# A change to a kernel

A Trainium2 kernel in raw Bass. Each change is traced through the code before it is run; then its result is given, and at the end why.

## The inputs

From the reference program:

~~~python
D_MODEL = 1024
BATCH = 1
SEQ = 256
DEPTH = 1
CHUNK = 64
N_PREV_CHUNKS = 8
BAND = N_PREV_CHUNKS + 1
D_MIX = D_MODEL
HEAD_DIM = 64
ATTN_WIDTH = D_MIX // 2
N_ATTN_HEADS = ATTN_WIDTH // HEAD_DIM
CONV_WIDTH = D_MIX // 4
CONV_K = 3
POOL_WIDTH = D_MIX - ATTN_WIDTH - CONV_WIDTH
POOL_WINDOWS = (2, 4, 8, 16)
N_POOL_GROUPS = len(POOL_WINDOWS)
POOL_GROUP = POOL_WIDTH // N_POOL_GROUPS
REL_CLIP = 128
D_IN = 3 * ATTN_WIDTH + 3 * CONV_WIDTH + POOL_WIDTH
D_FF = 4 * D_MODEL
EPS = 1e-6
NEG_INF = -1e30
DEPTH_2 = 2
MEM_DIM = D_MODEL // 4
MEM_HEADS = MEM_DIM // HEAD_DIM
MEM_LEN = 256
FOX_DIM = D_MODEL - MEM_DIM
FOX_HEADS = FOX_DIM // HEAD_DIM
CONV_DIM = D_MODEL - MEM_DIM
CONV_WIDTH_2 = 31
Q_BLOCK = 128
D_FF_2 = ((8 * D_MODEL // 3 + 127) // 128) * 128
N_EXPERTS = 8
TOP_K = 2
EXPERT_FF = 7 * D_MODEL // 2
EXPERT_BLOCK = 128
N_FOX = (DEPTH_2 + 1) // 2
N_CONV = DEPTH_2 // 2
NEG_INF_2 = -1e30
_drawn_inputs = setup_inputs
def setup_inputs(seed=0):
    out = dict(first_inputs(seed))
    for name, value in second_inputs(seed + 1).items():
        if name != "x":
            out[name + "_2"] = value
    return out
def setup_inputs(seed=0):
    import zlib
    import numpy as np
    out = dict(_drawn_inputs(seed))
    spreads = {}
    factors = {'q_norm_g': 6.065,
     'k_norm_g': 6.351,
     'rel_bias': 5.111,
     'norm_mix_2': 8.0,
     'norm_mem_2': 8.0,
     'norm_ffn_2': 5.003,
     'g_mq_2': 8.0,
     'g_mk_2': 8.0,
     'fox_g_q_2': 8.0,
     'fox_g_k_2': 8.0,
     'conv_b_in_2': 8.0,
     'conv_dw_b_2': 31.204,
     'conv_ln_g_2': 41.022,
     'conv_ln_b_2': 64.0}
    for name, (base, spread) in spreads.items():
        noise = np.random.default_rng([zlib.crc32(name.encode()), seed]).standard_normal(out[name].shape)
        drawn = base * np.exp(spread * noise) if base else spread * noise
        out[name] = __import__('jax').numpy.asarray(drawn.astype(out[name].dtype))
    for name, factor in factors.items():
        out[name] = (out[name] * factor).astype(out[name].dtype)
    return out
~~~

## The kernel

This version passes the check below. Parts that the changes do not touch are left out, as marked.

~~~python
from contextlib import ExitStack
import concourse.bass as bass
from concourse import mybir
F32 = mybir.dt.float32
F32R = mybir.dt.float32r
I32 = mybir.dt.int32
U32 = mybir.dt.uint32
ALU = mybir.AluOpType
ACT = mybir.ActivationFunctionType
AX_X = mybir.AxisListType.X
P = 128
D = 1024
KT = D // P
S = 256
NB = S // P
HD = 64
# ... lines 17 to 20 left out
REL_HEADS = 8
FOX_HEADS = 12
# ... lines 23 to 26 left out
CONV_TILES = 6
PE_TAPS = 16
N_DIAG = 12
N_EXPERTS = 8
# ... lines 31 to 86 left out
def block_kernel(nc, a, out):
# ... lines 88 to 149 left out
    with ctx:
        def sb(name, shape, dt=F32, stack=ctx):
            return stack.enter_context(nc.sbuf_tensor(name, shape, dt))
        def sem(name):
            return ctx.enter_context(nc.semaphore(name))
        x = sb("x", [P, NB, D])
        raw = sb("raw", [P, NRAW, GRAN])
        w_hi = sb("w_hi", [P, NSPLIT, GRAN], F32R)
        w_lo = sb("w_lo", [P, NSPLIT, GRAN], F32R)
# ... lines 159 to 165 stand in the diff
        ms = sb("ms", [P, 8, NB])
        rstd = sb("rstd", [P, 8, NB])
        mhalf = sb("mhalf", [P, NB * FOX_HEADS])
# ... lines 169 to 175 stand in the diff
        kT = sb("kT", [P, 8, S], stack=mixers)
        sc = sb("sc", [P, 2, NB, S], stack=mixers)
        pr = sb("pr", [P, 2, NB, S], stack=mixers)
        pT = sb("pT", [P, 2, NB * S], stack=mixers)
        nmax = sb("nmax", [P, 2, NB], stack=mixers)
        psumr = sb("psumr", [P, 4, NB], stack=mixers)
        rinv = sb("rinv", [P, 4, NB], stack=mixers)
        qss = sb("qss", [P, 3, NB * FOX_HEADS], stack=mixers)
        layer = ExitStack()
        proj0 = sb("proj0", [P, NB, 2560], stack=layer)
        relT = sb("relT", [P, REL_HEADS, 384], stack=layer)
        rel_row = sb("rel_row", [REL_HEADS, REL_LEN + 1], stack=layer)
        gbT, gcT = qT[:, 4:6, :], qT[:, 6:8, :]
        hiT, mT = kT[:, 4:6, :], kT[:, 6:8, :]
        zT = sb("zT", [P, 2, S + 2], stack=layer)
        uT = sb("uT", [P, 2, S + 16], stack=layer)
        win = sb("win", [P, 2, 2, S + 16], stack=layer)
        invcnt = sb("invcnt", [P, 2, S], stack=layer)
        yT = sb("yT", [P, 2, S], stack=layer)
        cw = sb("cw", [P, 2, CONV_K], stack=layer)
        pscale = sb("pscale", [P, 2], stack=layer)
        pool_w = sb("pool_w", [P, 2, P], stack=layer)
        layer.close()
# ... lines 199 to 205 stand in the diff
        lf_lo = sb("lf_lo", [P, NB, FOX_HEADS], F32R, stack=layer)
        negtri_r = sb("negtri_r", [P, NB, S], F32R, stack=layer)
        negc = sb("negc", [P, NB, FOX_HEADS], stack=layer)
        layer.close()
        layer = ExitStack()
        proj2 = sb("proj2", [P, NB, 1792], stack=layer)
        sig = qT[:, 0:2, :]
        glu = sb("glu", [P, CONV_TILES, S + DW_K - 1], stack=layer)
        kvm2 = sb("kvm2", [P, NB, 512], stack=layer)
        dwy = sb("dwy", [P, CONV_TILES, S], stack=layer)
        dwq = sb("dwq", [P, CONV_TILES, S], stack=layer)
        diag = dwq[:].rearrange("p k s -> p (k s)").rearrange("p (n c) -> p n c", c=P)
        stat = sb("stat", [P, 3, S], stack=layer)
        cb_in = sb("cb_in", [P, 2 * CONV_TILES], stack=layer)
        dw = sb("dw", [P, CONV_TILES, DW_K], stack=layer)
        dwb = sb("dwb", [P, CONV_TILES], stack=layer)
# ... lines 222 to 265 left out
        bank = [ctx.enter_context(nc.psum_tensor(f"bank{i}", [P, 512], F32)) for i in range(8)]
        rel_rows_dram = nc.dram_tensor("rel_rows_dram", (REL_HEADS, REL_LEN + 1), F32, kind="Internal").ap()
        rel_band_dram = nc.dram_tensor("rel_band_dram", (REL_HEADS, P, 384), F32, kind="Internal").ap()
        x_in = [sem(f"x_in{h}") for h in range(2)]
        raw_in = [sem(f"raw_in{i}") for i in range(NRAW)]
        hi_made, lo_made, w_used = sem("hi_made"), sem("lo_made"), sem("w_used")
        start_in, mem_in, const_in, early_in, l1_in, l2_in, moe_in = (
# ... lines 273 to 279 stand in the diff
        j_act, j_dve, x_upd = sem("j_act"), sem("j_dve"), sem("x_upd")
        sq_made, qss_made, qroot_made, qk_made = (sem(n) for n in ("sq_made", "qss_made", "qroot_made", "qk_made"))
        s_psum, s_sb, s_max, s_exp = sem("s_psum"), sem("s_sb"), sem("s_max"), sem("s_exp")
# ... lines 283 to 290 stand in the diff
        ln_hi, ln_lo = sem("ln_hi"), sem("ln_lo")
        z_made, zhi_made, zlo_made, gap_made, router_hi_made, router_lo_made, r_sb, rt_psum, r_psum, g_exp, ch_made, rk_psum, items_made = (
            sem(n) for n in ("z_made", "zhi_made", "zlo_made", "gap_made", "router_hi_made", "router_lo_made", "r_sb", "rt_psum", "r_psum", "g_exp", "ch_made", "rk_psum", "items_made"))
        pickg_zero, pickg_made, pick_made, y_act, y_dve, sc_psum = sem("pickg_zero"), sem("pickg_made"), sem("pick_made"), sem("y_act"), sem("y_dve"), sem("sc_psum")
        act_own, dve_own, pool_own = sem("act_own"), sem("dve_own"), sem("pool_own")
        out_done = sem("out_done")
# ... lines 297 to 304 left out
        CHUNK_STEP = {c: c - 1 + (c >= PICKG_CHUNK) + 2 * (c > GATHER_CHUNK) for c in range(1, MOE_CHUNKS + 1)}
        PICKG_STEP, GATHER_STEP = PICKG_CHUNK - 1, GATHER_CHUNK + 1
        TA, TD, TM = act_steps(len(tkinds)), dve_steps(len(tkinds)), len(tkinds)
        def plain_jobs(j):
            return sum(not o for o in is_out_job[:j + 1])
# ... lines 310 to 316 stand in the diff
                (lng[:], a["conv_ln_g_2"]), (lnb[:], a["conv_ln_b_2"])],
            moe=[(router[:], a["moe_router_2"][0].rearrange("(t p) e -> p t e", p=P)),
                 (gain_b[:], bass.AP(a["norm_ffn_2"].tensor, D, [[0, P], [1, D]]))],
        )
        HEADS0 = [(0, h // 2, h // 2, h % 2 * HD, proj0, 1024 + h * HD, h) for h in range(REL_HEADS)]
        HEADS1 = [(1, h // 2, h // 2, h % 2 * HD, proj1, 2 * FOXW + h * HD, h) for h in range(FOX_HEADS)]
        HEADS1 += [(None, 6 + h // 2, 6 + h // 2, h % 2 * HD, kvm1, 256 + h * HD, h) for h in range(MEM_HEADS)]
        HEADS2 = [(None, 6 + h // 2, 6 + h // 2, h % 2 * HD, kvm2, 256 + h * HD, h) for h in range(MEM_HEADS)]
        def keys(kind, b):
            return S if kind is None else (b + 1) * P
        def pt_at(kind, b, kt):
            return (kt * NB + b if kind is None else kt + b) * P
        MQ1, MQ2 = 3 * FOXW + FOX_HEADS, 1536
# ... lines 330 to 336 left out
        def _(sp):
            sp.dma_start(ident[:], a["c_ident"]).then_inc(start_in, 16)
# ... lines 339 to 385 left out
        def _(pool):
            pool.memset(pool_w[:], 0.0).then_inc(pool_zero, 1)
            own = [1]
            pool.memset(mhalf[:], -0.5).then_inc(pool_own, 1)
            def roots(mean, sums, count, width, done):
                own[0] += 1
                pool.tensor_scalar(mean, sums, 1.0 / count, EPS, ALU.mult, ALU.add).then_inc(pool_own, 1)
# ... lines 393 to 416 left out
            pool.wait_ge(moe_in, 16 * len(LOADS["moe"]))
            for h in range(2):
                pool.wait_ge(x_upd, at_x["nffn1"] - 2 + 2 * h)
                part = slice(h * 512, (h + 1) * 512)
                for b in range(NB):
                    pool.tensor_tensor(zrow[:, b, part], x[:, b, part], gain_b[:, part], ALU.mult).then_inc(z_made, 1)
# ... lines 423 to 427 left out
        def _(pe):
            def tstep(t, sources, base=None):
# ... lines 430 to 436 left out
                for k, src in enumerate(sources):
                    mm = pe.transpose(b[:, k * P:(k + 1) * P], src, ident[:])
                mm.then_inc(t_psum, 1)
            def parts3(outs, hi, lo, wh, wl, start, stop):
# ... lines 441 to 443 left out
                for o, h in zip(outs, wh):
                    mm = pe.matmul(o, lo, h, start=False, stop=stop)
                return mm
            def across(g, n, lhs, kt0, outs, first, last, middle=None):
                slot = g % NSPLIT
                for kk in range(4):
# ... lines 450 to 453 left out
                    for b, o in enumerate(outs):
                        mm = parts3([o], lhs(0, kt0 + kk, b), lhs(1, kt0 + kk, b), [wh], [wl],
                                    first and kk == 0, last and kk == 3)
                mm.then_inc(w_used, 1)
            def down(g, lhs, kt0, outs, first, last):
                slot = g % NSPLIT
                for kk in range(2):
                    wh = [w_hi[:, slot, kk * D + h * 512:kk * D + (h + 1) * 512] for h in range(2)]
                    wl = [w_lo[:, slot, kk * D + h * 512:kk * D + (h + 1) * 512] for h in range(2)]
                    for b, o in enumerate(outs):
                        mm = parts3(o, lhs(0, kt0 + kk, b), lhs(1, kt0 + kk, b), wh, wl,
                                    first and kk == 0, last and kk == 1)
                mm.then_inc(w_used, 1)
# ... lines 467 to 519 left out
            def cols_t(t, src, cols):
                tstep(t, [src[:, b, c:c + P] for c in cols for b in range(NB)])
            def heads(first, todo, between=None):
                for i in range(len(todo) + 2):
                    if i < len(todo):
                        h = first + i
                        kind, qt, kt_, r = todo[i][:4]
                        if i >= 2:
                            pe.wait_ge(s_exp, NB * (h - 1))
# ... lines 529 to 538 stand in the diff
                        kind = todo[i - 1][0]
                        if i - 1 >= 2:
                            pe.wait_ge(p_sb, h - 1)
                        for b in range(NB):
                            pe.wait_ge(s_exp, NB * h + b + 1)
                            for kt in range(keys(kind, b) // P):
                                at_col = pt_at(kind, b, kt)
                                mm = pe.transpose(bank[2 + (i - 1) % 2][:, at_col:at_col + P],
                                                  pr[:, (i - 1) % 2, b, kt * P:(kt + 1) * P], ident[:])
                        mm.then_inc(p_psum, 1)
                    if i >= 2:
                        h = first + i - 2
                        kind, v, vc = todo[i - 2][0], *todo[i - 2][4:6]
# ... lines 552 to 554 left out
                        for b in range(NB):
                            tiles = keys(kind, b) // P
                            for kt in range(tiles):
                                at_col = pt_at(kind, b, kt)
                                mm = pe.matmul(bank[4 + (i - 2) % 2][:, b * HD:(b + 1) * HD],
                                               pT[:, (i - 2) % 2, at_col:at_col + P],
                                               v[:, kt, vc:vc + HD], start=kt == 0, stop=kt == tiles - 1)
                        mm.then_inc(o_psum, 1)
                    if between is not None:
# ... lines 564 to 570 left out
            pe.wait_ge(j_dve, plain_jobs(at["in0"]["j"] + 4))
            for k in range(4):
                cols_t(t + k, proj0, [1536 + 256 * k, 1536 + 256 * k + P])
            pe.wait_ge(qk_made, 2)
            t = at["qk0"]["t"]
# ... lines 576 to 582 stand in the diff
            for k in range(2):
                mm = pe.matmul(bank[0][:, k * S:(k + 1) * S], pool_w[:, k, :], mT[:, k, :], start=True, stop=True)
            mm.then_inc(pool_psum, 1)
            pe.wait_ge(o_sb, 2 * (at["heads0"]["h"] + REL_HEADS))
            for k in range(2):
# ... lines 588 to 633 left out
            pe.wait_ge(lf_made, 1)
            for b in range(NB):
                for s in range(b + 1):
                    mm = pe.matmul(bank[4][:, b * FOX_HEADS:(b + 1) * FOX_HEADS],
                                   negtri[:, s, b * P:(b + 1) * P], lf[:, 3, s, :], start=s == 0, stop=s == b)
            mm.then_inc(c_psum, 1)
            pe.wait_ge(lf_lo_made, 1)
            for k in range(FOX_HEADS // 2):
# ... lines 642 to 647 stand in the diff
                    for s in range(NB):
                        for part in (lf_hi, lf_lo):
                            mm = pe.matmul(bk[:, hh * S:(hh + 1) * S], bcast(part[:, s, 2 * k + hh], P), negtri_r[:, s, :],
                                           start=s == 0 and part is lf_hi, stop=s == 1 and part is lf_lo)
                mm.then_inc(dec_psum, 1)
            t = at["qk1"]["t"]
            pe.wait_ge(qk_made, 4)
            for k in range(6):
# ... lines 656 to 661 stand in the diff
                    cols_t(at["qk1"]["t"] + 6, proj1, [MQ1, MQ1 + P])
                    cols_t(at["qk1"]["t"] + 7, kvm1, [0, P])
                if i == 7:
                    pe.wait_ge(t_act, act_steps(at["qk1"]["t"] + 7))
            heads(at["heads1"]["h"], HEADS1, beside_heads1)
# ... lines 667 to 715 left out
            def taps(k):
                if k >= 2:
                    pe.wait_ge(dw_acc, k - 1)
                for i in range(PE_TAPS):
                    pe.wait_ge(diag_made, k * PE_TAPS + i + 1)
                    mm = pe.matmul(bank[6 + k % 2][:, 0:S], diag[:, (k * PE_TAPS + i) % N_DIAG, :], glu[:, k, i:i + S],
                                   start=i == 0, stop=i == PE_TAPS - 1)
                    mm.then_inc(tap_used, 1)
# ... lines 724 to 732 left out
            for k in range(4, CONV_TILES):
                mm = channel_mean(k)
            mm.then_inc(mu_psum, 1)
            cols_t(at["mix2"]["t"], mix, [768, 768 + P])
            for k in range(CONV_TILES):
                pe.wait_ge(sqc_made, k + 1)
                mm = pe.matmul(bank[1][:, 0:S], onesm[:], dwq[:, k, :], start=k == 0, stop=k == CONV_TILES - 1)
            mm.then_inc(var_psum, 1)
# ... lines 741 to 746 left out
            for half in range(2):
# ... lines 748 to 750 left out
                for kt in range(4 * half, 4 * half + 4):
                    hi, lo = (a_at(part, "nffn1", kt)[:, 0, :] for part in (a_hi, a_lo))
                    for n, (w, tile) in enumerate(((router_hi, hi), (router_lo, hi), (router_hi, lo))):
                        mm = pe.matmul(bank[4][0:N_EXPERTS, 0:S], w[:, kt, :], tile,
                                       start=kt == 0 and n == 0, stop=kt == KT - 1 and n == 2)
            mm.then_inc(r_psum, 1)
            pe.wait_ge(r_sb, 1)
            for b in range(NB):
                mm = pe.transpose(bank[5][:, b * N_EXPERTS:(b + 1) * N_EXPERTS], logit_t[:, b * P:(b + 1) * P],
                                  ident[0:N_EXPERTS, 0:N_EXPERTS])
            mm.then_inc(rt_psum, 1)
# ... lines 762 to 766 left out
            for s in range(NB):
                mm = pe.matmul(bank[4][:, 16:24], negtri[:, 0, P:S], chosen[:, s, :], start=s == 0, stop=s == 1)
            mm.then_inc(rk_psum, 1)
# ... lines 770 to 772 left out
            def gather(k, dst):
                for kk in range(4):
                    kt = 4 * k + kk
                    for b in range(NB):
                        for part in (z_hi, z_lo):
                            mm = pe.matmul(dst[:, kk * P:(kk + 1) * P], part[:, b, kt * P:(kt + 1) * P], pick[:, b, :],
                                           start=b == 0 and part is z_hi, stop=b == NB - 1 and part is z_lo)
                mm.then_inc(t_psum, 1)
# ... lines 781 to 792 left out
            with pe.Fori(0, items) as i:
# ... lines 794 to 797 left out
                def chunk_t(c):
                    pe.wait_ge(h_made, i * MOE_CHUNKS + (HM + c))
                    t_free(CHUNK_STEP[c])
                    for kt in range(4):
                        mm = pe.transpose(bank[6 + (TM + CHUNK_STEP[c]) % 2][:, kt * P:(kt + 1) * P],
                                          mf_sb[:, (c - 1) % 2, 1, kt * P:(kt + 1) * P], ident[:])
                    mm.then_inc(t_psum, 1)
                pe.wait_ge(t_dve, i * MOE_TSTEPS + (TD + 2))
                for c in range(MOE_CHUNKS + 1):
# ... lines 807 to 821 left out
                    if c == PICKG_CHUNK:
                        pe.wait_ge(pickg_made, i + 1)
                        t_free(PICKG_STEP)
                        for b in range(NB):
                            mm = pe.transpose(bank[6 + (TM + PICKG_STEP) % 2][:, b * P:(b + 1) * P], pickg[:, b, :], ident[:])
                        mm.then_inc(t_psum, 1)
# ... lines 828 to 851 left out
        def _(act):
# ... lines 853 to 855 left out
            def chained(ins):
                own[0] += 1
                ins.then_inc(act_own, 1)
                act.wait_ge(act_own, own[0])
            def hi(g):
# ... lines 861 to 864 left out
                act.activation(w_hi[:, g % NSPLIT, 0:n], raw_at(g, n), ACT.Copy).then_inc(hi_made, 1)
# ... lines 866 to 871 left out
            def t_hi(t, dst, scales=(1.0, 1.0)):
                act.wait_ge(t_psum, t + 1)
                src = bank[6 + t % 2]
                if scales[0] == 1.0:
                    act.activation(dst, src[:].rearrange("p (k s) -> p k s", k=2), ACT.Copy).then_inc(t_act, 1)
                else:
                    act.activation(dst[:, 0, :], src[:, 0:S], ACT.Copy, scale=scales[0])
                    act.activation(dst[:, 1, :], src[:, S:2 * S], ACT.Copy, scale=scales[1]).then_inc(t_act, 1)
# ... lines 880 to 904 left out
            def mem_out(stage, name, n, m, dst):
# ... lines 906 to 912 left out
                act.activation(dst, bank[4][:], ACT.Copy, scale=rstd[:, m, 0:1]).then_inc(kv_act, 1)
                squares(n, x, squares_ff)
                act.wait_ge(rstd_made, n + 1)
            def copy_out(j, g_end, dst, n):
                act.wait_ge(w_used, g_end + 1)
                act.activation(dst, bank[2 * (j % 2)][:, 0:dst.shape[-1]], ACT.Copy, scale=rstd[:, n, 0:1]).then_inc(j_act, 1)
            def exps(first, todo, before=None):
                for i in range(len(todo) + 1):
# ... lines 921 to 923 left out
                    if i < len(todo):
# ... lines 925 to 928 left out
                        for b in range(NB):
                            act.wait_ge(s_max, NB * h + (NB if todo[i][0] is None else b + 1))
# ... lines 931 to 934 left out
                    if i >= 1:
# ... lines 936 to 939 left out
                        act.activation(pT[:, (i - 1) % 2, 0:n], bank[2 + (i - 1) % 2][:, 0:n], ACT.Copy).then_inc(p_sb, 1)
# ... lines 941 to 945 left out
            def t_copy(t, dst, gain=None):
                act.wait_ge(t_psum, t + 1)
                src = bank[6 + t % 2][:].rearrange("p (k s) -> p k s", k=2)
                if gain is None:
                    act.activation(dst, src, ACT.Copy).then_inc(t_act, 1)
                else:
                    act.activation(dst, src, ACT.Copy, scale=hcol[:, gain:gain + 1]).then_inc(t_act, 1)
            act.wait_ge(start_in, 32)
            for dst, src in LOADS["const"]:
                act.dma_start(dst, src).then_inc(const_in, 16)
# ... lines 956 to 963 left out
            act.wait_ge(pool_zero, 1)
# ... lines 965 to 968 left out
            for k in range(5):
# ... lines 970 to 975 left out
                if k == 2:
                    act.wait_ge(rel_out, 16)
                    act.dma_start(rel_band_dram,
                                  bass.AP(rel_rows_dram.tensor, P - 1, [[REL_LEN + 1, REL_HEADS], [-1, P], [1, 384]]))\
                        .then_inc(rel_band, 16)
# ... lines 981 to 989 stand in the diff
                    square_heads(proj0, 0, REL_HEADS)
                if k == 2:
                    act.wait_ge(qss_made, 1)
                    square_heads(proj0, 512, REL_HEADS)
            t = at["conv0"]["t"]
# ... lines 995 to 1003 left out
            act.activation(a_at(a_hi, "mix0", 4, 2), yT[:], ACT.Copy).then_inc(cp_hi, 1)
            act.wait_ge(pool_psum, 1)
            act.activation(a_at(a_hi, "mix0", 6)[:, 0, :], bank[0][:, 0:S], ACT.Copy, scale=pscale[:, 0:1])
            act.activation(a_at(a_hi, "mix0", 7)[:, 0, :], bank[0][:, S:2 * S], ACT.Copy, scale=pscale[:, 1:2]).then_inc(cp_hi, 1)
# ... lines 1008 to 1035 left out
            for k, (c0, n) in enumerate(FOX_JOBS):
# ... lines 1037 to 1039 left out
                if k == 1:
                    act.wait_ge(lf_x, 1)
                    chained(act.activation(lf[:, 1], lf[:, 1], ACT.Exp, scale=-1.0))
                    act.activation(lf[:, 2], lf[:, 1], ACT.Ln, bias=1.0).then_inc(lf_ln, 1)
                if k == 2:
                    act.wait_ge(j_act, plain_jobs(at["in1"]["j"] + 2))
                    act.wait_ge(j_dve, plain_jobs(at["in1"]["j"] + 2))
                    square_heads(proj1, 0, FOX_HEADS)
                if k == 3:
                    act.activation(negtri_r[:], negtri[:], ACT.Copy)
                    act.wait_ge(lf_made, 1)
                    act.activation(lf_hi[:], lf[:, 3], ACT.Copy).then_inc(lf_hi_made, 1)
                if k == 4:
                    act.wait_ge(j_act, plain_jobs(at["in1"]["j"] + 4))
                    act.wait_ge(j_dve, plain_jobs(at["in1"]["j"] + 4))
                    square_heads(proj1, FOXW, FOX_HEADS)
                if k == 6:
                    act.wait_ge(kv_act, 1)
                    act.wait_ge(kv_dve, 1)
# ... lines 1059 to 1065 stand in the diff
            square_heads(proj1, MQ1, MEM_HEADS, FOXW)
            t = at["qk1"]["t"]
            for k in range(6):
                t_copy(t + k, (qT, kT)[k // 3][:, 2 * (k % 3):2 * (k % 3) + 2, :], (GFQ, GFK)[k // 3])
            def beside_heads1(i):
# ... lines 1071 to 1114 left out
            act.wait_ge(l2_in, 16 * len(LOADS["l2"]))
# ... lines 1116 to 1127 left out
            def diagonals(k):
                for i in range(PE_TAPS):
# ... lines 1130 to 1132 left out
                    act.activation(diag[:, n % N_DIAG, :], ident[:], ACT.Copy, scale=dw[:, k, i:i + 1]).then_inc(diag_made, 1)
# ... lines 1134 to 1143 left out
            for k in range(CONV_TILES):
# ... lines 1145 to 1147 left out
                if k % 2 == 1:
                    act.wait_ge(silu2, k + 1)
                    act.activation(a_at(a_hi, "mix2", k - 1, 2), dwq[:, k - 1:k + 1, :], ACT.Copy).then_inc(ln_hi, 1)
# ... lines 1151 to 1153 left out
            act.wait_ge(moe_in, 16 * len(LOADS["moe"]))
            act.activation(router_hi[:], router[:], ACT.Copy).then_inc(router_hi_made, 1)
# ... lines 1156 to 1158 left out
            for b in range(NB):
                act.activation(z_hi[:, b, :], zrow[:, b, :], ACT.Copy, scale=rstd[:, NFFN1, b:b + 1]).then_inc(zhi_made, 1)
# ... lines 1161 to 1166 left out
            def y_out():
                act.activation(y_sb[:, 0:512], bank[0][:], ACT.Copy).then_inc(y_act, 1)
# ... lines 1169 to 1173 left out
            with act.Fori(0, items) as i:
                def e_hi(k):
# ... lines 1176 to 1178 left out
                    act.activation(w_hi[:, g % NSPLIT, :], raw_at(g, GRAN), ACT.Copy).then_inc(hi_made, 1)
# ... lines 1180 to 1187 left out
                for c in range(MOE_CHUNKS + 1):
# ... lines 1189 to 1191 left out
                    if c == PICKG_CHUNK:
                        step_in(PICKG_STEP)
                        act.activation(pickgT[:, 0:P], bank[6 + (TM + PICKG_STEP) % 2][:, 0:P], ACT.Copy).then_inc(t_act, 1)
# ... lines 1195 to 1214 left out
        def _(dve):
            own = [0]
            done = [0]
            def chained(ins):
                own[0] += 1
                ins.then_inc(dve_own, 1)
                dve.wait_ge(dve_own, own[0])
            def lo(g):
                dve.wait_ge(hi_made, g + 1)
                n = n_el(g)
                dve.tensor_tensor(w_lo[:, g % NSPLIT, 0:n], raw_at(g, n), w_hi[:, g % NSPLIT, 0:n].bitcast(F32),
                                  ALU.subtract).then_inc(lo_made, 1)
            def lo_to(g):
# ... lines 1228 to 1233 stand in the diff
                if scales[0] == 1.0:
                    dve.tensor_tensor(dst, src[:].rearrange("p (k s) -> p k s", k=2), hi_part.bitcast(F32),
                                      ALU.subtract).then_inc(t_dve, 1)
                else:
                    for k in range(2):
                        ins = dve.scalar_tensor_tensor(dst[:, k, :], src[:, k * S:(k + 1) * S], scales[k],
                                                       hi_part[:, k, :].bitcast(F32), ALU.mult, ALU.subtract)
# ... lines 1241 to 1256 left out
            def add_out(stage, name, n):
                for k in range(2):
# ... lines 1259 to 1261 left out
                    for b in range(NB):
                        xs = x[:, b, k * 512:(k + 1) * 512]
                        dve.tensor_tensor(xs, xs, bank[2 * (j % 2) + b][:], ALU.add).then_inc(x_upd, 1)
                    norm_lo(name, n, k)
                dve.wait_ge(rstd_made, n + 1)
            def add_acc(stage, name, n, m, dst):
# ... lines 1268 to 1270 left out
                for h in range(2):
                    for b in range(NB):
                        xs = x[:, b, h * 512:(h + 1) * 512]
                        dve.tensor_tensor(xs, xs, bank[2 * b + h][:], ALU.add).then_inc(x_upd, 1)
# ... lines 1275 to 1288 left out
            def scale_heads(q, src, c0, nh):
                dve.wait_ge(qroot_made, q + 1)
                for b in range(NB):
                    v = src[:, b, c0:c0 + nh * HD].rearrange("p (h d) -> p h d", d=HD)
                    ins = dve.tensor_tensor(v, v, bcast(qss[:, 2, b * nh:(b + 1) * nh], HD), ALU.mult)
                ins.then_inc(qk_made, 1)
            def softmax_sides(first, todo, mixcol, between=None):
                for i in range(len(todo) + 2):
                    if i < len(todo):
                        h = first + i
                        kind, hh = todo[i][0], todo[i][6]
# ... lines 1300 to 1303 left out
                        if kind == 0:
                            for b in range(NB):
                                c0, n = P * (1 - b), keys(kind, b)
                                dve.tensor_tensor(sc[:, i % 2, b, 0:n], src[:, b, 0:n], relT[:, hh, c0:c0 + n], ALU.add)\
                                    .then_inc(s_sb, 1)
                            src = sc[:, i % 2, :, :]
                        elif kind == 1:
# ... lines 1311 to 1317 stand in the diff
                        else:
                            for b in range(NB):
                                dve.wait_ge(s_sb, NB * h + b + 1)
                                dve.tensor_reduce(nmax[:, i % 2, b:b + 1], src[:, b, 0:keys(kind, b)], AX_X, ALU.max,
                                                  negate=True).then_inc(s_max, 1)
                    if i >= 2:
                        h, k = first + i - 2, (i - 2) % 2
                        dve.wait_ge(s_exp, NB * (h + 1))
                        chained(dve.reciprocal(rinv[:, (i - 2) % 4, :], psumr[:, (i - 2) % 4, :]))
# ... lines 1327 to 1331 left out
                    if between is not None:
# ... lines 1333 to 1341 left out
            for k in range(5):
# ... lines 1343 to 1345 left out
                if k == 0:
                    dve.wait_ge(const_in, 16 * len(LOADS["const"]))
                    for i in (GQ0, GFQ, GMQ0, GMQ1):
                        ins = dve.tensor_scalar(hcol[:, i:i + 1], hcol[:, i:i + 1], HD ** -0.5, None, ALU.mult)
                    chained(ins)
# ... lines 1351 to 1353 left out
                if k == 1:
                    sum_heads(0, REL_HEADS)
                if k == 2:
                    scale_heads(0, proj0, 0, REL_HEADS)
                    sum_heads(1, REL_HEADS)
# ... lines 1359 to 1364 stand in the diff
            def conv_tap(i):
                if i == 0:
                    chained(dve.tensor_tensor(zT[:, :, CONV_K - 1:], gcT, hiT, ALU.mult))
                for k in range(2):
                    z = zT[:, k, i:i + S]
                    if i == 0:
                        ins = dve.tensor_scalar(yT[:, k, :], z, cw[:, k, 0:1], None, ALU.mult)
                    else:
                        ins = dve.scalar_tensor_tensor(yT[:, k, :], z, cw[:, k, i:i + 1], yT[:, k, :], ALU.mult, ALU.add)
                chained(ins)
                if i == CONV_K - 1:
                    dve.tensor_tensor(yT[:], yT[:], gbT, ALU.mult).then_inc(y_made, 1)
            def pool_window(n):
# ... lines 1378 to 1385 left out
                if n == len(POOL_WINDOWS) - 1:
                    dve.tensor_tensor(mT, mT, uT[:, :, 16:], ALU.subtract).then_inc(m_made, 1)
# ... lines 1388 to 1395 left out
            dve.tensor_tensor(a_at(a_lo, "mix0", 4, 2), yT[:], a_at(a_hi, "mix0", 4, 2).bitcast(F32), ALU.subtract).then_inc(cp_lo, 1)
            dve.wait_ge(cp_hi, 2)
            for k in range(2):
                ins = dve.scalar_tensor_tensor(a_at(a_lo, "mix0", 6 + k)[:, 0, :], bank[0][:, k * S:(k + 1) * S], pscale[:, k:k + 1],
# ... lines 1400 to 1416 left out
            for k, (c0, n) in enumerate(FOX_JOBS):
# ... lines 1418 to 1420 left out
                if k == 0:
# ... lines 1422 to 1424 left out
                    for b in range(NB):
                        ins = dve.tensor_tensor(lf[:, 0, b, :], proj1[:, b, c0:c0 + n], fb[:], ALU.add)
                    chained(ins)
                    dve.scalar_tensor_tensor(lf[:, 1], lf[:, 0], -1.0, lf[:, 0], ALU.mult, ALU.max).then_inc(lf_x, 1)
                if k == 2:
                    dve.wait_ge(lf_ln, 1)
                    dve.scalar_tensor_tensor(lf[:, 3], lf[:, 0], 0.0, lf[:, 2], ALU.min, ALU.subtract).then_inc(lf_made, 1)
                if k == 3:
                    sum_heads(2, FOX_HEADS)
                if k == 4:
                    dve.wait_ge(lf_hi_made, 1)
                    dve.tensor_tensor(lf_lo[:], lf[:, 3], lf_hi[:].bitcast(F32), ALU.subtract).then_inc(lf_lo_made, 1)
                    scale_heads(2, proj1, 0, FOX_HEADS)
                    sum_heads(3, FOX_HEADS)
                if k == 6:
                    scale_heads(3, proj1, FOXW, FOX_HEADS)
                    sum_heads(4, MEM_HEADS)
                if k == 7:
# ... lines 1443 to 1448 stand in the diff
                    sum_heads(5, MEM_HEADS, FOXW)
                if i == 1:
                    scale_heads(5, proj1, MQ1, MEM_HEADS)
            softmax_sides(at["heads1"]["h"], HEADS1, 0, beside_heads1)
            lo_to(at["out1"]["g"] + 2)
            for k in range(4):
# ... lines 1455 to 1483 left out
            dve.wait_ge(l2_in, 16 * len(LOADS["l2"]))
# ... lines 1485 to 1488 left out
            for k in range(3):
                dve.wait_ge(t_act, act_steps(t + 2 * k))
                dve.wait_ge(t_psum, t + 2 * k + 2)
                for m in range(2):
                    ch = 2 * k + m
                    ins = dve.scalar_tensor_tensor(glu[:, ch, DW_K - 1:], bank[6 + (t + 2 * k + 1) % 2][:, m * S:(m + 1) * S],
# ... lines 1495 to 1500 left out
            def other_taps(k):
                for i in range(PE_TAPS, DW_K):
# ... lines 1503 to 1507 left out
                    else:
                        dve.wait_ge(dve_own, own[0] - 1)
                        ins = dve.scalar_tensor_tensor(y, u, dw[:, k, i:i + 1], y, ALU.mult, ALU.add)
# ... lines 1511 to 1521 left out
            for k in range(CONV_TILES):
                dve.tensor_tensor(dwy[:, k, :], dwy[:, k, :], bank[0][:, 0:S], ALU.subtract).then_inc(cent_made, 1)
# ... lines 1524 to 1530 left out
            for k in range(0, CONV_TILES, 2):
                dve.wait_ge(ln_hi, k // 2 + 1)
                dve.tensor_tensor(a_at(a_lo, "mix2", k, 2), dwq[:, k:k + 2, :], a_at(a_hi, "mix2", k, 2).bitcast(F32),
                                  ALU.subtract).then_inc(ln_lo, 1)
            dve.wait_ge(router_hi_made, 1)
            dve.tensor_tensor(router_lo[:], router[:], router_hi[:].bitcast(F32), ALU.subtract).then_inc(router_lo_made, 1)
# ... lines 1537 to 1552 left out
            dve.tensor_tensor(chosen[:], onehot[:, 0], onehot[:, 1], ALU.add).then_inc(ch_made, 1)
# ... lines 1554 to 1556 left out
            for b in range(NB):
                dve.scalar_tensor_tensor(z_lo[:, b, :], zrow[:, b, :], rstd[:, NFFN1, b:b + 1], z_hi[:, b, :].bitcast(F32),
                                         ALU.mult, ALU.subtract).then_inc(zlo_made, 1)
# ... lines 1560 to 1570 left out
            dve.tensor_scalar(n_items[:], count[:, 1:2], float(N_EXPERTS), None, ALU.add).then_inc(items_made, 1)
# ... lines 1572 to 1575 left out
            def xg_lo_out(k, src):
                dve.tensor_tensor(xg_lo[:, 4 * k:4 * k + 4, :], src[:].rearrange("p (k s) -> p k s", k=4),
                                  xg_hi[:, 4 * k:4 * k + 4, :].bitcast(F32), ALU.subtract).then_inc(t_dve, 1)
            def y_out():
                dve.tensor_copy(y_sb[:, 512:D], bank[1][:]).then_inc(y_dve, 1)
            def add_y(n):
                b, half = n // 2, n % 2
                xs = x[:, b, half * 512:(half + 1) * 512]
                dve.tensor_tensor(xs, xs, bank[2 - 2 * b + half][:], ALU.add).then_inc(x_upd, 1)
# ... lines 1585 to 1598 left out
            with dve.Fori(0, items) as i:
                def e_lo(k):
                    g = NG + k
                    dve.wait_ge(hi_made, i * MOE_GRANULES + (g + 1))
                    dve.tensor_tensor(w_lo[:, g % NSPLIT, :], raw_at(g, GRAN), w_hi[:, g % NSPLIT, :].bitcast(F32),
                                      ALU.subtract).then_inc(lo_made, 1)
                def step_hi(k):
                    dve.wait_ge(t_act, i * MOE_TSTEPS + (TA + 2 + k + 1))
                def chunk_lo(c):
                    step_hi(CHUNK_STEP[c])
                    dve.tensor_tensor(mf_lo[:, (c - 1) % 2, :, :],
                                      bank[6 + (TM + CHUNK_STEP[c]) % 2][:].rearrange("p (k s) -> p k s", k=4),
                                      mf_hi[:, (c - 1) % 2, :, :].bitcast(F32), ALU.subtract).then_inc(t_dve, 1)
# ... lines 1612 to 1655 left out
def kernel(**inputs):
# ... lines 1657 to 1660 left out
    def cols(array, tiles):
# ... lines 1662 to 1700 left out
~~~

## The check

Each version is built for the chip and then run in the instruction-level simulator with its race detector on. The run must end, and the outputs must be finite and agree with the reference within bounds. A version can fail by a data race, a semaphore race, a deadlock, NaN or inf, wrong values, a read of memory that it has not written, or a refusal by the build. The simulator fills memory that was never written with NaN and refuses most reads of bytes that still belong to an earlier tile. The race detector takes semaphore waits and drains, with what follows from them, as order. Queue order serves between TensorE's matmuls and transposes, except in the row-tile case below; on another engine it does not order a compute instruction's write after an earlier compute instruction's read, whatever the distance. It also counts as data races, when nothing orders them, two engines on one PSUM bank and 32-partition quadrant, reads included; two matmuls from different row tiles of one tiling mode into one bank and quadrant; and two Pool instructions in which different Q7 cores both read or both write the same 16 partitions, the cores being counted from each operand's start partition. A wait on an engine's compute instruction covers its earlier compute instructions. Most reads of SBUF or PSUM bytes last written under another tensor's name are refused, padding included.

## Change 1, to the kernel above

~~~diff
--- before.py
+++ after.py
@@ -159,7 +159,6 @@
         a_hi = sb("a_hi", [P, A_TILES, S], F32R)
         a_lo = sb("a_lo", [P, A_TILES, S], F32R)
         ident = sb("ident", [P, P])
-        ident_r = sb("ident_r", [P, P], F32R)
         gcol = sb("gcol", [P, 8, KT])
         hcol = sb("hcol", [P, 8])
         ss = sb("ss", [P, 8, NB])
@@ -169,7 +168,7 @@
         eps = sb("eps", [P, 1])
         negtri = sb("negtri", [P, NB, S])
         iota = sb("iota", [P, P])
-        mask_r = sb("mask_r", [P, 2, NB, S], F32R)
+        masks = sb("masks", [P, 2, P])
         mixers = ExitStack()
         mix = sb("mix", [P, NB, D], stack=mixers)
         qT = sb("qT", [P, 8, S], stack=mixers)
@@ -199,7 +198,7 @@
         layer = ExitStack()
         proj1 = sb("proj1", [P, NB, 2572], stack=layer)
         kvm1 = sb("kvm1", [P, NB, 512], stack=layer)
-        decay = sb("decay", [P, FOX_HEADS, S], stack=layer)
+        decay = sb("decay", [P, FOX_HEADS, 3 * P], stack=layer)
         fb = sb("fb", [P, FOX_HEADS], stack=layer)
         lf = sb("lf", [P, 4, NB, FOX_HEADS], stack=layer)
         lf_hi = sb("lf_hi", [P, NB, FOX_HEADS], F32R, stack=layer)
@@ -273,7 +272,7 @@
             sem(n) for n in ("start_in", "mem_in", "const_in", "early_in", "l1_in", "l2_in", "moe_in"))
         rel_in, rel_ext, rel_out, rel_band, rel_back = (
             sem(n) for n in ("rel_in", "rel_ext", "rel_out", "rel_band", "rel_back"))
-        pool_zero, mask_made = sem("pool_zero"), sem("mask_made")
+        pool_zero = sem("pool_zero")
         ss_made, rstd_made = sem("ss_made"), sem("rstd_made")
         kv_act, kv_dve = sem("kv_act"), sem("kv_dve")
         t_psum, t_act, t_dve = sem("t_psum"), sem("t_act"), sem("t_dve")
@@ -283,8 +282,9 @@
         p_psum, p_sb, o_psum, o_sb = sem("p_psum"), sem("p_sb"), sem("o_psum"), sem("o_sb")
         y_made, m_made, pool_psum, cp_hi, cp_lo = (sem(n) for n in ("y_made", "m_made", "pool_psum", "cp_hi", "cp_lo"))
         f_made, silu_made, h_made = sem("f_made"), sem("silu_made"), sem("h_made")
-        lf_x, lf_ln, lf_made, lf_hi_made, lf_lo_made, c_psum, c_sb, dec_psum, dec_sb = (
-            sem(n) for n in ("lf_x", "lf_ln", "lf_made", "lf_hi_made", "lf_lo_made", "c_psum", "c_sb", "dec_psum", "dec_sb"))
+        lf_x, lf_ln, lf_made, lf_hi_made, lf_lo_made, c_psum, c_sb, dec_psum, dec_sb, dec_masked = (
+            sem(n) for n in ("lf_x", "lf_ln", "lf_made", "lf_hi_made", "lf_lo_made", "c_psum", "c_sb", "dec_psum", "dec_sb",
+                             "dec_masked"))
         diag_made, tap_used, dw_acc = sem("diag_made"), sem("tap_used"), sem("dw_acc")
         mu_psum, cent_made, sqc_made, var_psum, sd_made, ln_made, silu2 = (
             sem(n) for n in ("mu_psum", "cent_made", "sqc_made", "var_psum", "sd_made", "ln_made", "silu2"))
@@ -310,7 +310,7 @@
         LOADS = dict(
             const=[(hcol[0:HD, :], a["g_heads"]),
                    (hcol[HD:P, :], a["g_heads"]), (negtri[:], a["c_negtri"]), (iota[:], a["c_iota"]),
-                   (pr[:], a["c_masks"])],
+                   (masks[:], a["c_masks"][:, :, 0, 0:P])],
             early=[(invcnt[:], a["c_invcnt"]), (cw[:], a["conv_w"]), (pscale[:], a["pool_scale"])],
             l1=[(fb[:], bass.AP(a["fox_b_f_2"].tensor, 0, [[0, P], [1, FOX_HEADS]]))],
             l2=[(cb_in[:], a["conv_b_in_2"]), (dw[:], a["conv_dw_2"]), (dwb[:], a["conv_dw_b_2"]),
@@ -529,10 +529,7 @@
                         for b in range(NB):
                             o = bank[i % 2][:, b * S:b * S + keys(kind, b)]
                             mm = pe.matmul(o, qT[r:r + HD, qt, b * P:(b + 1) * P], kT[r:r + HD, kt_, 0:keys(kind, b)],
-                                           start=True, stop=kind is None)
-                            if kind is not None:
-                                mm = pe.matmul(o[:, b * P:(b + 1) * P], ident_r[:], mask_r[:, kind, b, b * P:(b + 1) * P],
-                                               start=False, stop=True)
+                                           start=True, stop=True)
                         mm.then_inc(s_psum, 1)
                     if 1 <= i <= len(todo):
                         h = first + i - 1
@@ -576,7 +573,6 @@
             for k in range(4):
                 cols_t(t + k, proj0, [256 * k, 256 * k + P])
             pe.wait_ge(t_act, act_steps(t + 3))
-            pe.wait_ge(mask_made, 2)
             heads(at["heads0"]["h"], HEADS0)
             pe.wait_ge(m_made, 1)
             pe.wait_ge(s_exp, NB * (at["heads0"]["h"] + REL_HEADS))
@@ -642,6 +638,7 @@
                 bk = bank[4 + (k + 1) % 2]
                 if k >= 2:
                     pe.wait_ge(dec_sb, k - 1)
+                    pe.wait_ge(dec_masked, k - 1)
                 if k == 1:
                     pe.wait_ge(c_sb, 1)
                 for hh in range(2):
@@ -656,6 +653,7 @@
                 cols_t(t + k, proj1, [256 * k, 256 * k + P])
             pe.wait_ge(t_act, act_steps(t + 5))
             pe.wait_ge(dec_sb, FOX_HEADS // 2)
+            pe.wait_ge(dec_masked, FOX_HEADS // 2)
             def beside_heads1(i):
                 if i == 3:
                     pe.wait_ge(qk_made, 6)
@@ -981,9 +979,6 @@
                 if k == 3:
                     act.wait_ge(rel_band, 16)
                     act.dma_start(relT[:], rel_band_dram.rearrange("h p m -> p h m")).then_inc(rel_back, 16)
-                    act.activation(ident_r[:], ident[:], ACT.Copy).then_inc(mask_made, 1)
-                    act.wait_ge(const_in, 16 * len(LOADS["const"]))
-                    act.activation(mask_r[:], pr[:], ACT.Copy).then_inc(mask_made, 1)
                 if k == 1:
                     act.wait_ge(j_act, plain_jobs(at["in0"]["j"] + 1))
                     act.wait_ge(j_dve, plain_jobs(at["in0"]["j"] + 1))
@@ -1059,7 +1054,8 @@
                     square_heads(kvm1, 0, MEM_HEADS)
             for k in range(FOX_HEADS // 2):
                 act.wait_ge(dec_psum, k + 1)
-                act.activation(decay[:, 2 * k:2 * k + 2, :], bank[4 + (k + 1) % 2][:].rearrange("p (k s) -> p k s", k=2),
+                act.activation(decay[:, 2 * k:2 * k + 2, P:2 * P],
+                               bank[4 + (k + 1) % 2][:].rearrange("p (k s) -> p k s", k=2)[:, :, 0:P],
                                ACT.Copy).then_inc(dec_sb, 1)
             act.wait_ge(j_act, plain_jobs(at["in1"]["j"] + 7))
             act.wait_ge(j_dve, plain_jobs(at["in1"]["j"] + 7))
@@ -1228,6 +1224,10 @@
                 while done[0] <= min(g, NG + AHEAD - 1):
                     lo(done[0])
                     done[0] += 1
+            def mask_over(kind, repeats):
+                tri = masks[:, kind, :]
+                part, cols = (list(d) for d in tri.ap)
+                return bass.AP(tri.tensor, tri.offset, [part, *[[0, n] for n in repeats], cols])
             def t_lo(t, dst, hi_part, scales=(1.0, 1.0)):
                 dve.wait_ge(t_act, act_steps(t))
                 src = bank[6 + t % 2]
@@ -1311,7 +1311,7 @@
                             for b in range(NB):
                                 n = keys(kind, b)
                                 dve.scalar_tensor_tensor(sc[:, i % 2, b, 0:n], src[:, b, 0:n], negc[:, b, hh:hh + 1],
-                                                         decay[:, hh, 0:n], ALU.subtract, ALU.add).then_inc(s_sb, 1)
+                                                         decay[:, hh, b * P:b * P + n], ALU.subtract, ALU.add).then_inc(s_sb, 1)
                             src = sc[:, i % 2, :, :]
                         if kind is None:
                             dve.tensor_reduce(nmax[:, i % 2, :], src, AX_X, ALU.max, negate=True).then_inc(s_max, NB)
@@ -1359,6 +1359,7 @@
                 if k == 3:
                     scale_heads(1, proj0, 512, REL_HEADS)
             dve.wait_ge(rel_back, 16)
+            chained(dve.tensor_tensor(relT[:, :, P:2 * P], relT[:, :, P:2 * P], mask_over(0, [REL_HEADS]), ALU.add))
             t = at["conv0"]["t"]
             dve.wait_ge(early_in, 16 * (len(LOADS["early"]) + 4))
             dve.wait_ge(t_act, act_steps(t + 3))
@@ -1443,6 +1444,13 @@
                     scale_heads(4, kvm1, 0, MEM_HEADS)
             dve.wait_ge(c_psum, 1)
             dve.tensor_copy(negc[:], bank[4][:, 0:NB * FOX_HEADS].rearrange("p (b h) -> p b h", b=NB)).then_inc(c_sb, 1)
+            for k in range(FOX_HEADS // 2):
+                dve.wait_ge(dec_psum, k + 1)
+                pair = decay[:, 2 * k:2 * k + 2, :].rearrange("p h (c s) -> p h c s", c=3)
+                dve.tensor_tensor(pair[:, :, 0:3:2, :],
+                                  bank[4 + (k + 1) % 2][:].rearrange("p (h c s) -> p h c s", h=2, c=2),
+                                  mask_over(1, [2, NB]), ALU.add).then_inc(dec_masked, 1)
+            dve.wait_ge(dec_masked, FOX_HEADS // 2)
             dve.wait_ge(dec_sb, FOX_HEADS // 2)
             def beside_heads1(i):
                 if i == 0:
~~~

### Trace

1. The diff, in order.
- `ident_r` goes. `mask_r` [P,2,NB,S] becomes `masks` [P,2,P].
- `decay` widens from S to 3*P columns per head.
- The semaphore `mask_made` goes and `dec_masked` is added.
- The mask DMA now targets `masks` instead of `pr`, taking `[:, :, 0, 0:P]` of the DRAM array.
- PE drops the mask matmul, and the score matmul gets `stop=True`. The `mask_made` wait goes.
- PE gains two `dec_masked` waits.
- ACT drops the two mask copies. Its decay copy now writes only `P:2*P` from `0:P` of each half bank.
- DVE gains `mask_over`, an in-place add on `relT`, a loop over banks 4/5 writing `decay` and a new column offset in the scores.

2. Space. Outside the layers, 512 bytes (`ident_r`) and 4096 (`mask_r`) leave and 1024 (`masks`) enters, a fall of 3584 per partition. Layer 1 grows by 12*128*4 = 6144. Its printed tiles now sum to 20576 + 4096 + 18432 + 48 + 384 + 96 + 96 + 2048 + 96 = 45872. Layer 0 without `rel_row` is already 20480 + 12288 + 2064 + 2176 + 4352 + 2048 + 2048 + 24 + 8 + 1024 = 46512. Layer 0 therefore stays above layer 1, and it sits on a smaller base than before, so the peak falls.

3. Who writes `masks` before DVE reads it? The const DMA does, under that name. DVE runs `dve.wait_ge(const_in, 16 * len(LOADS["const"]))` at k == 0, before the `relT` add. The list still has five entries. The removed ACT wait on `const_in` belonged to the removed copy of `pr`. PE's `ident_r` and `mask_r` operands are gone as well, so their `mask_made` wait has nothing left to cover in the printed lines.

4. Layer 0 mask values. With b=0, c0=128 and n=128, the score reads `relT` columns 128:256. With b=1, c0=0 and n=256, the diagonal keys 128:256 again meet columns 128:256. One add on `relT[:, :, P:2*P]` therefore masks both diagonal blocks, provided the mask's b=0 and b=1 triangles agree; the array's contents are left out. `mask_over(0, [8])` gives the shape [P,8,128], equal to the slice. `chained` waits for completion before DVE goes on, and `rel_back` precedes the add.

5. Layer 1 layout. `pair` is [P,2,3,128], and `0:3:2` selects thirds 0 and 2. The bank viewed `(h c s)` is [P,2,2,128], and `mask_over(1, [2, 2])` has the same shape. Third 0 holds masked keys 0:128, third 2 masked keys 128:256, and ACT writes third 1 with unmasked keys 0:128. Reading b=0 at 0:128 gives the masked first block. Reading b=1 at 128:384 gives unmasked first and masked second. The values fit, and the ACT and DVE writes are disjoint in SBUF. The add has one PSUM input and one SBUF input with an fp32 SBUF output, which is legal for VectorE.

6. Can the new PE waits deadlock? For k=2 PE needs `dec_sb` 1 and `dec_masked` 1. DVE reaches its loop after `c_psum` 1, and PE increments that before the decay matmuls. DVE increment 1 needs only `dec_psum` 1, given by PE at k=0. At k=5 PE needs 4, and DVE at loop k=3 needs `dec_psum` 4, given by PE's k=3 step. The final wait of 6 follows PE's sixth increment. The count closes without a cycle. `c_sb` is incremented before the DVE loop, so PE k=1 also gets through. DVE's preceding job tail was already ahead of its old `dec_sb` wait, and nothing printed there needs a decay matmul.

7. Reuse of banks 4 and 5 by PE. Step k=2 writes bank 5 after both counters reach 1, so both readers of k=0 are done. Step k=3 writes bank 4 after both reach 2. The heads' use of banks 4 and 5 comes after both reach 6. TensorE against either reader is ordered.

8. What orders the two readers against each other? For k=0 the bank is 4 + 1%2 = 5. ACT runs:
`act.wait_ge(dec_psum, k + 1)` and then the copy from `bank[4 + (k + 1) % 2]`, incrementing `dec_sb`.
DVE runs:
`dve.wait_ge(dec_psum, k + 1)` and then the `tensor_tensor` from `bank[4 + (k + 1) % 2]`, incrementing `dec_masked`.
Both are released by `dec_psum` = 1. ACT's printed loop has no wait on `dec_masked`. DVE's has none on `dec_sb` until after the loop. The reads cover all 128 partitions of bank 5, hence all four quadrants.

9. Could an earlier wait supply that order by chance? DVE's earlier waits concern work ACT issued before its decay loop, such as the k == 6 squares. They do not cover ACT's later decay copy. ACT has no printed wait between its k=0 gate and its copy. DVE's `c_sb` increment precedes its mask read, so it cannot signal that the read is over.

10. A middle trip: k=3 uses bank 4. PE writes it after `dec_sb` >= 2 and `dec_masked` >= 2, then raises `dec_psum` to 4. ACT and DVE both start from that 4 on bank 4. At the last trip, k=5, the bank is 4 + 6%2 = 4, and both start from 6. The same unordered pair exists on all six trips.

11. Does read against read count? The Trainium skill's PSUM page says two engines on one bank and quadrant at once collide, reads against reads included. It names ScalarE-read with VectorE-read as measured, with disjoint columns no defence. Here ACT's columns 0:128 and 256:384 are even the same ones DVE reads in part. The check counts this as a data race.

12. Weighing. Space, mask placement, DMA ordering and counters close. The concurrent bank 5 read at k=0 has no ordering chain, repeats on banks 4 and 5, and depends on no left-out value. The `negc` copy reads bank 4 while ACT's first read is of bank 5, and PE k=1 waits for `c_sb`, so that pair is ordered. The forecast is a data race by PSUM bank conflict between ScalarE and VectorE in the decay loop.

Verdict before the run: it fails with a data race (chance of passing: 4 in 100).

### Result

The version failed with a data race.

~~~text
PsumBankConflict: PSUM bank conflict (core 0): Activation READ(bank5) and the earlier DVE READ(bank5) both use PSUM bank 5, partitions 0-31, and nothing orders them: the earlier instruction is DVE instruction #251 and engine Activation is only synchronized with DVE instructions through #239.
Prior Instruction I-8074 : DVE TensorTensor wait:S[dec_psum]>=1 out=[dt.float32@decay_set:[[4608, 128], [384, 2], [256, 2], [1, 128]]] in=[dt.float32@bank5_set:[[512, 128], [1, 512]], dt.float32@masks_set+128:[[256, 128], [0, 2], [0, 2], [1, 128]]] op=AluOpType.add  update:S[dec_masked]++1
Current Instruction I-6540 : ACT Activation wait:S[dec_psum]>=1 out=[dt.float32@decay_set+128:[[4608, 128], [384, 2], [1, 128]]] in=[dt.float32@bank5_set:[[512, 128], [256, 2], [1, 128]], 0, 1, 0] func=ActivationFunctionType.Copy  update:S[dec_sb]++1
~~~

## Trying a fix

Step 8 found this: on bank 5, the prior DVE TensorTensor (#251) and the current Activation copy both wait only for `dec_psum` >= 1. Activation is synchronized with DVE only through #239. Making DVE wait for `dec_sb` instead orders all six trips.

~~~diff
--- before.py
+++ after.py
@@ -1446,5 +1446,5 @@
             dve.tensor_copy(negc[:], bank[4][:, 0:NB * FOX_HEADS].rearrange("p (b h) -> p b h", b=NB)).then_inc(c_sb, 1)
             for k in range(FOX_HEADS // 2):
-                dve.wait_ge(dec_psum, k + 1)
+                dve.wait_ge(dec_sb, k + 1)
                 pair = decay[:, 2 * k:2 * k + 2, :].rearrange("p h (c s) -> p h c s", c=3)
                 dve.tensor_tensor(pair[:, :, 0:3:2, :],
~~~

DVE reads after ACT's copy, which itself follows `dec_psum`; ACT's next read of that bank follows PE's `dec_masked` wait. No cycle appears: ACT's loop needs only `dec_psum`, and DVE already waited there for all six `dec_sb` counts. The remaining risk is a hidden second fault: wider `decay` ends at byte 43104 of the layer and now overlaps `cb_in` and `dw`, whose loads' issue point is left out. A pass is likely. Chance of passing: 82 in 100.

The patched version passed the check.

The pass confirms that ordering ACT's read before DVE's on each trip removes the conflict, and that the hidden overlap feared in the forecast brought no failure; it was not run on a chip. The patch cures the fault, keeps the whole change and gives up only the two readers' overlap on one bank. It leaves DVE's later `dve.wait_ge(dec_sb, FOX_HEADS // 2)` redundant, since the loop's last wait already asks for six.

## Why change 1 failed

The deciding rule stands in the check and in the Trainium skill's PSUM page: two engines on one bank and quadrant conflict, reads against reads included. The kernel before the change had ACT as the only reader of the decay matmuls' output, so a count from PE was enough.

A chip would be harmed if the reads overlap: that page measured ScalarE-read with VectorE-read raising the collision error, with readers mostly getting wrong data. This kernel on a chip is not run.

The trace in hindsight. The forecast was right. Step 8 decided it by setting the two readers' waits side by side and computing the bank, step 9 ruled out an accidental order, and step 11 supplied the read-against-read rule. Recounted, the layer sums 45872 and 46512, the fall of 3584 and the growth of 6144 all hold. Step 10's banks and counts hold too, though the message names only one conflict, so no run showed the later trips conflicting. Step 4 left the equality of the mask triangles open, and step 6 leaned on job loops partly left out. The failure settles neither. The patched version keeps the `masks` load, the `relT` add, the wider `decay` and both `dec_masked` waits in PE, and its pass supports those parts.

To carry over. When a change gives a PSUM bank a second reading engine, check that waits, direct or through another engine, order the two reads wherever they share a 32-partition quadrant. A shared producer count, and waits that hold back only the next PE write, leave ScalarE and VectorE free to read one bank and quadrant together.
